# A change to a kernel

A Trainium2 kernel in raw Bass. Each change is traced through the code before it is run; then its result is given, and at the end why.

## The inputs

From the reference program:

~~~python
D_MODEL = 1024
BATCH = 1
SEQ = 256
DEPTH = 2
N_MIXERS = 2
N_A = (DEPTH + 1) // 2
N_B = DEPTH // 2
EPS = 1e-6
MLA_HEADS = 16
MLA_Q_LORA = 384
MLA_KV_LORA = 256
MLA_NOPE = 64
MLA_ROPE = 32
MLA_V = 64
MLA_IN = MLA_Q_LORA + MLA_KV_LORA + MLA_ROPE
ROPE_THETA = 10000.0
Q_BLOCK = 128
HG_HEADS = 8
HG_DK = 128
HG_DV = D_MODEL // HG_HEADS
HG_WIDTH = HG_HEADS * HG_DK
HG_VWIDTH = HG_HEADS * HG_DV
HG_IN = 2 * HG_WIDTH + 2 * HG_VWIDTH
HG_CHUNK = 64
D_FF = 3584
N_EXPERTS = 8
TOP_K = 2
D_FF_EXPERT = 3584
kernel_name = 'hybrid_mla_hgrn2_moe'
_drawn_inputs = setup_inputs
def setup_inputs(seed: int = 0) -> dict:
    key = jax.random.key(seed)
    ks = jax.random.split(key, 26)
    x = jax.random.normal(ks[0], (BATCH, SEQ, D_MODEL), jnp.float32)
    offset = jax.random.randint(ks[1], (BATCH, 1), 0, 1024, dtype=jnp.int32)
    positions = jnp.arange(SEQ, dtype=jnp.int32)[None, :] + offset
    return {
        'x': x,
        'positions': positions,
        'mix_norm': _gain(ks[2], (DEPTH, D_MODEL)),
        'ffn_norm': _gain(ks[3], (DEPTH, D_MODEL)),
        'final_norm': _gain(ks[4], (D_MODEL,)),
        'mla_w_in': _w(ks[5], (N_A, D_MODEL, MLA_IN), D_MODEL),
        'mla_q_norm': _gain(ks[6], (N_A, MLA_Q_LORA)),
        'mla_w_q_up': _w(ks[7], (N_A, MLA_Q_LORA, MLA_HEADS * (MLA_NOPE + MLA_ROPE)), MLA_Q_LORA),
        'mla_kv_norm': _gain(ks[8], (N_A, MLA_KV_LORA)),
        'mla_w_kv_up': _w(ks[9], (N_A, MLA_KV_LORA, MLA_HEADS * (MLA_NOPE + MLA_V)), MLA_KV_LORA),
        'mla_w_o': _w(ks[10], (N_A, MLA_HEADS * MLA_V, D_MODEL), MLA_HEADS * MLA_V),
        'hgrn_w_in': _w(ks[11], (N_B, D_MODEL, HG_IN), D_MODEL),
        'hgrn_lower_bounds': 0.5 * jax.random.normal(ks[12], (DEPTH, HG_WIDTH), jnp.float32),
        'hgrn_out_norm': _gain(ks[13], (N_B, HG_DV)),
        'hgrn_w_o': _w(ks[14], (N_B, HG_VWIDTH, D_MODEL), HG_VWIDTH),
        'ffn_w_gate': _w(ks[15], (N_A, D_MODEL, D_FF), D_MODEL),
        'ffn_w_up': _w(ks[16], (N_A, D_MODEL, D_FF), D_MODEL),
        'ffn_w_down': _w(ks[17], (N_A, D_FF, D_MODEL), D_FF),
        'moe_router': _w(ks[18], (N_B, D_MODEL, N_EXPERTS), D_MODEL),
        'moe_w_gate': _w(ks[19], (N_B, N_EXPERTS, D_MODEL, D_FF_EXPERT), D_MODEL),
        'moe_w_up': _w(ks[20], (N_B, N_EXPERTS, D_MODEL, D_FF_EXPERT), D_MODEL),
        'moe_w_down': _w(ks[21], (N_B, N_EXPERTS, D_FF_EXPERT, D_MODEL), D_FF_EXPERT),
    }
def setup_inputs(seed=0):
    import zlib
    import numpy as np
    out = dict(_drawn_inputs(seed))
    spreads = {}
    factors = {}
    for name, (base, spread) in spreads.items():
        noise = np.random.default_rng([zlib.crc32(name.encode()), seed]).standard_normal(out[name].shape)
        drawn = base * np.exp(spread * noise) if base else spread * noise
        out[name] = __import__('jax').numpy.asarray(drawn.astype(out[name].dtype))
    for name, factor in factors.items():
        out[name] = (out[name] * factor).astype(out[name].dtype)
    return out
~~~

## The kernel

This version passes the check below. Parts that the changes do not touch are left out, as marked.

~~~python
from contextlib import ExitStack
import numpy as np
import concourse.bass as bass
from concourse import mybir
F32 = mybir.dt.float32
F32R = mybir.dt.float32r
I32 = mybir.dt.int32
U32 = mybir.dt.uint32
ALU = mybir.AluOpType
ACT = mybir.ActivationFunctionType
AX = mybir.AxisListType
P = 128
D = 1024
SEQ = 256
TT = SEQ // P
KD = D // P
HALF = 512
EPS = 1e-6
HEADS, NOPE, ROPE, VD = 16, 64, 32, 64
QL, KVL = 384, 256
MLA_IN = QL + KVL + ROPE
QD = NOPE + ROPE
ROPE_THETA = 10000.0
HG, DK, CH = 8, 128, 64
NCH = SEQ // CH
FF = 3584
FB = FF // HALF
E = 8
RAW, SPLIT, CW = 6, 3, 2048
# ... lines 30 to 35 stand in the diff
C_O = C_KVUP + N_KVUP
C_FFN = C_O + N_O
C_DOWN = C_FFN + 4 * FB
# ... lines 39 to 42 left out
MAX_EXTRA = 3
MAX_ITEMS = E + MAX_EXTRA
def dense_chunks(w):
# ... lines 46 to 52 stand in the diff
    for b in range(FB):
        for m in ("ffn_w_gate", "ffn_w_up"):
            out += [rows(w[m][0], 4 * q, 4 * q + 4, b * HALF, (b + 1) * HALF) for q in range(2)]
    out += [rows(w["ffn_w_down"][0], 2 * k, 2 * k + 2) for k in range(2 * FB)]
    for b in (2, 3, 0, 1, 4, 5, 6, 7):
        out += [rows(w["hgrn_w_in"][0], 4 * q, 4 * q + 4, b * HALF, (b + 1) * HALF) for q in range(2)]
# ... lines 59 to 72 left out
def trunk(nc, w, out):
# ... lines 74 to 76 left out
    def sem(name):
        return ctx.enter_context(nc.semaphore(name))
    with ctx:
# ... lines 80 to 87 left out
        ident = sb("ident", [P, P])
        ss = sb("ss", [P, 2 * TT])
        rms = sb("rms", [P, 2 * TT])
        warm = sb("warm", [P, 2])
# ... lines 92 to 94 left out
        rstd = sb("rstd", [P, 2 * TT])
        bank = [ctx.enter_context(nc.psum_tensor(f"bank{i}", [P, HALF], F32)) for i in range(8)]
        raw_loaded = [sem(f"raw_loaded{i}") for i in range(RAW)]
        hi_ready, lo_ready, chunk_used = sem("hi_ready"), sem("lo_ready"), sem("chunk_used")
# ... lines 99 to 109 left out
        const_ready = sem("const_ready")
# ... lines 111 to 115 left out
        def dve_link(ins):
            steps["dve"] += 1
            ins.then_inc(dve_step, 1)
            nc.vector.wait_ge(dve_step, steps["dve"])
# ... lines 120 to 140 left out
        def split_hi(c, base=0, turn=0):
            n = width(c)
            nc.scalar.wait_ge(raw_loaded[c % RAW], turn + 16 * (c // RAW + 1))
            if c >= SPLIT:
                nc.scalar.wait_ge(chunk_used, base + (c - SPLIT + 1))
            nc.scalar.activation(w_hi[:, c % SPLIT, 0:n], w_raw[:, c % RAW, 0:n],
                                 ACT.Copy).then_inc(hi_ready, 1)
        def split_lo(c, base=0):
            n = width(c)
            nc.vector.wait_ge(hi_ready, base + (c + 1))
            nc.vector.tensor_tensor(w_lo[:, c % SPLIT, 0:n], w_raw[:, c % RAW, 0:n],
                                    w_hi[:, c % SPLIT, 0:n].bitcast(F32),
                                    ALU.subtract).then_inc(lo_ready, 1)
        def chunk_here(c, base=0):
            nc.tensor.wait_ge(lo_ready, base + (c + 1))
        def weights(c, k, n0, n1, n):
            return w_hi[:, c % SPLIT, k * n + n0:k * n + n1], w_lo[:, c % SPLIT, k * n + n0:k * n + n1]
        def mm3(o, a, b, start, stop):
            nc.tensor.matmul(o, a[0], b[0], start=start, stop=False)
            nc.tensor.matmul(o, a[0], b[1], start=False, stop=False)
            return nc.tensor.matmul(o, a[1], b[0], start=False, stop=stop)
        def tok(a, k, t):
            return a[0][:, k, t * P:(t + 1) * P], a[1][:, k, t * P:(t + 1) * P]
        hnT = (hnT_hi, hnT_lo)
# ... lines 165 to 172 left out
        def rng(lo, hi):
            return range(lo, hi)
        def warm_sqrt():
            nc.scalar.activation(warm[:, 1:2], warm[:, 0:1], ACT.Sqrt)
        def norm_act(k, t):
            if k == 0:
                nc.scalar.wait_ge(x_loaded[t], 16)
            elif k < 4:
                nc.scalar.wait_ge(h_added, 4 * (k - 1) + 2 * (t + 1))
            nc.scalar.activation(hn[:, t, :], h[:, t, :], ACT.Square,
                                 accum_out=ss[:, t:t + 1]).then_inc(sq_done, 1)
            nc.scalar.wait_ge(ms_ready, TT * k + t + 1)
            nc.scalar.activation(rms[:, t:t + 1], ss[:, t:t + 1], ACT.Sqrt).then_inc(rms_ready, 1)
# ... lines 186 to 198 left out
        def transpose_pe(k, b0, t):
            nc.tensor.wait_ge(hn_ready, TT * k + t + 1)
            for g in range(2):
                for j in range(4):
                    col = (4 * g + j) * P
# ... lines 204 to 208 left out
        def transpose_act(k, b0, t):
            for g in range(2):
                nc.scalar.wait_ge(nT_done, 4 * k + 2 * t + g + 1)
                nc.scalar.activation(hnT_hi[:, 4 * g:4 * g + 4, t * P:(t + 1) * P],
                                     bank4(b0 + 2 * t + g), ACT.Copy).then_inc(nT_hi_ready, 1)
        def transpose_dve(k, b0, t):
            for g in range(2):
                nc.vector.wait_ge(nT_hi_ready, 4 * k + 2 * t + g + 1)
                nc.vector.tensor_tensor(hnT_lo[:, 4 * g:4 * g + 4, t * P:(t + 1) * P],
                                        bank4(b0 + 2 * t + g),
                                        hnT_hi[:, 4 * g:4 * g + 4, t * P:(t + 1) * P].bitcast(F32),
                                        ALU.subtract).then_inc(nT_lo_ready, 1)
        def transposed(k, t, g):
            nc.tensor.wait_ge(nT_lo_ready, 4 * k + 2 * t + g + 1)
        def out_proj_pe(c0, n_chunks, src, b0, before=None, between=None):
            def products(q, t):
                if before:
                    before(q, t)
                for k in range(2):
                    kt = 2 * q + k
# ... lines 229 to 233 left out
            for q in range(n_chunks - 2):
# ... lines 235 to 237 left out
                last.then_inc(chunk_used, 1)
                if between:
                    between(q)
            for t in range(TT):
                for q in (n_chunks - 2, n_chunks - 1):
# ... lines 243 to 245 left out
                    if t == TT - 1:
                        last.then_inc(chunk_used, 1)
                if t == 0:
                    last.then_inc(out_done, 1)
        def residual_dve(stage, t, c_last, b0):
            if t == 0:
                nc.vector.wait_ge(out_done, stage + 1)
            else:
                nc.vector.wait_ge(chunk_used, c_last + 1)
            for n in range(2):
                part = h[:, t, n * HALF:(n + 1) * HALF]
# ... lines 257 to 272 left out
        with ph:
            qg = sb("qg", [P, QL], where=ph)
# ... lines 275 to 285 left out
            cqv = sb("cqv", [P, TT, MLA_IN], where=ph)
            krp = sb("krp", [P, TT, QD], where=ph)
            krT = sb("krT", [P, SEQ], where=ph)
            cT_hi = sb("cT_hi", [P, 5, SEQ], F32R, where=ph)
            cT_lo = sb("cT_lo", [P, 5, SEQ], F32R, where=ph)
            q_sb = sb("q_sb", [P, TT, HEADS * QD], where=ph)
            qT = sb("qT", [QD, HEADS, SEQ], where=ph)
            kT = sb("kT", [QD, HEADS, SEQ], where=ph)
            rt = sb("rt", [P, 4, HEADS * ROPE // 2], where=ph)
            nmax = sb("nmax", [P, 4, TT], where=ph)
            psum_ = sb("prob_sum", [P, 4, TT], where=ph)
            prcp = sb("prcp", [P, 4, TT], where=ph)
# ... lines 298 to 304 stand in the diff
            trig_ready = sem("trig_ready")
            red_ready = sem("red_ready")
            cq_squared = sem("cq_squared")
            krp_ready = sem("krp_ready")
# ... lines 309 to 314 stand in the diff
            cT_lo_ready = sem("cT_lo_ready")
            krT_ready = sem("krT_ready")
            kr_spread = sem("kr_spread")
            q_copied = sem("q_copied")
            q_roped = sem("q_roped")
            kn_done = sem("kn_done")
            kn_copied = sem("kn_copied")
            v_done = sem("v_done")
            v_copied = sem("v_copied")
            qT_done = sem("qT_done")
            qT_copied = sem("qT_copied")
# ... lines 326 to 342 left out
            def _(pool):
                nc.gpsimd.memset(warm[:], 1.0).then_inc(const_ready, 1)
                pool_link(nc.gpsimd.memset(ident[:], 0.0))
                nc.gpsimd.affine_select(out=ident[:], in_=ident[:], compare_op=ALU.not_equal, fill=1.0,
                                        base=0, pattern=[[-1, P]], channel_multiplier=1
                                        ).then_inc(const_ready, 1)
# ... lines 349 to 352 left out
                nc.gpsimd.memset(krp[:], 0.0).then_inc(const_ready, 1)
                pool_link(nc.gpsimd.memset(mask[:], 0.0))
                for b in (0, 2):
                    nc.gpsimd.affine_select(out=mask[:, b * P:(b + 1) * P], in_=mask[:, b * P:(b + 1) * P],
                                            compare_op=ALU.is_ge, fill=NEG, base=0, pattern=[[-1, P]],
                                            channel_multiplier=1).then_inc(const_ready, 1)
                nc.gpsimd.wait_ge(const_ready, 5)
                nc.gpsimd.wait_ge(krT_ready, 1)
                nc.gpsimd.tensor_copy(kT[NOPE:QD, :, :],
                                      krT[NOPE:QD, :].unsqueeze(1).broadcast_to([ROPE, HEADS, SEQ])
                                      ).then_inc(kr_spread, 1)
# ... lines 364 to 386 stand in the diff
                act.wait_ge(const_ready, 3)
                nc.scalar.activation(cos[:], absr[:], ACT.Sin, bias=halfpi[:], scale=-1.0
                                     ).then_inc(trig_ready, 1)
# ... lines 390 to 426 stand in the diff
                    else:
# ... lines 428 to 436 stand in the diff
                                         ACT.Copy).then_inc(qT_copied, 1)
# ... lines 438 to 444 stand in the diff
                    act.wait_ge(probT_done, i + 1)
                    if i >= PT:
                        act.wait_ge(pv_done, i - PT + 1)
                    nc.scalar.activation(probT[:, i % PT, :], bank[2 + i % 2][:, 0:3 * P], ACT.Copy
                                         ).then_inc(probT_copied, 1)
                def o_act(u):
# ... lines 451 to 459 stand in the diff
                    if i % 2 == 0 and i >= 2:
                        o_act(i // 2 - 1)
                o_act(HEADS // 2 - 1)
                split_hi(C_O + 3)
                warm_sqrt()
                split_hi(C_FFN)
            @block.vector
            def _(dve):
# ... lines 468 to 476 left out
                dve.wait_ge(const_ready, 3)
# ... lines 478 to 488 left out
                dve_link(nc.vector.scalar_tensor_tensor(ang[:], absr[:], -p2, turns[:], ALU.mult, ALU.add))
                dve_link(nc.vector.scalar_tensor_tensor(turns[:], absr[:], -p3, ang[:], ALU.mult, ALU.add))
                nc.vector.tensor_scalar(turns[:], turns[:], float(np.float32(np.pi)), -float(np.float32(np.pi)),
# ... lines 492 to 510 stand in the diff
                def rotate(dst, src, t, n):
                    hf = ROPE // 2
                    c = cos[:, t, :].unsqueeze(1).broadcast_to([P, n, hf])
                    s = sin[:, t, :].unsqueeze(1).broadcast_to([P, n, hf])
                    x1, x2 = src[:, :, 0:hf], src[:, :, hf:ROPE]
# ... lines 516 to 518 left out
                    nc.vector.tensor_tensor(tmp[2], x2, c, ALU.mult)
                    dve_link(nc.vector.tensor_tensor(tmp[3], x1, s, ALU.mult))
# ... lines 521 to 541 stand in the diff
                    last = rotate(part, part, t, HEADS)
# ... lines 543 to 569 stand in the diff
                    dve.wait_ge(oT_hi_ready, u + 1)
                    nc.vector.tensor_tensor(hnT_lo[:, u, :], bank[4 + u % 2][:, 0:SEQ],
                                            hnT_hi[:, u, :].bitcast(F32), ALU.subtract
                                            ).then_inc(oT_lo_ready, 1)
                for i in range(3):
# ... lines 575 to 580 stand in the diff
                        scores_dve(i + 3)
                    if i % 2 and i >= 3:
                        o_dve(i // 2 - 1)
                o_dve(HEADS // 2 - 1)
                split_lo(C_O + 3)
                split_lo(C_FFN)
                residual_and_norm_dve(0, C_O + N_O - 1, 0, 4)
            @block.tensor
            def _(pe):
# ... lines 590 to 633 stand in the diff
                    for a in range(2):
                        for k in range(N_KVUP):
                            wk = weights(C_KVUP + k, 0, (2 * u + a) * P, (2 * u + a + 1) * P, 0)
                            last = mm3(bank[6 + u % 2][:, a * SEQ:(a + 1) * SEQ], wk,
                                       (cT_hi[:, 3 + k, :], cT_lo[:, 3 + k, :]), k == 0, k == N_KVUP - 1)
                    last.then_inc(kn_done, 1)
                pe.wait_ge(q_copied, 6)
                for t in range(TT):
                    for n in range(2):
                        for k in range(N_KVUP):
                            wv = [x[:, (C_KVUP + k) % SPLIT, n * 1024:(n + 1) * 1024].rearrange(
                                "p (a b) -> p a b", a=8)[:, :, NOPE:NOPE + VD] for x in (w_hi, w_lo)]
                            last = mm3(bank[2 * t + n][:, :].rearrange("p (a b) -> p a b", a=8),
                                       tok(cT, 3 + k, t), wv, k == 0, k == N_KVUP - 1)
# ... lines 648 to 668 stand in the diff
                    sbank = bank[SB[i % 3]]
                    nc.tensor.matmul(sbank[:, 0:P], qT[:, i, 0:P], kT[:, i, 0:P], start=True, stop=True)
                    nc.tensor.matmul(sbank[:, P:3 * P], qT[:, i, P:SEQ], kT[:, i, :],
                                     start=True, stop=True).then_inc(score_done, 1)
                def prob_transposes(i):
                    pe.wait_ge(prob_ready, i + 1)
                    if i >= 2:
# ... lines 676 to 682 stand in the diff
                    u, r = i // 2, (i % 2) * VD
                    if i % 2 == 0 and u >= 2:
                        pe.wait_ge(oT_lo_ready, u - 1)
                    ob = bank[4 + u % 2]
                    nc.tensor.matmul(ob[r:r + VD, 0:SEQ], v_sb[:, 0, i * VD:(i + 1) * VD],
# ... lines 688 to 695 stand in the diff
                        scores(i + 3)
                    if i:
                        values(i - 1)
                def o_here(q, t):
                    if (q, t) == (0, 1):
                        values(HEADS - 1)
                    pe.wait_ge(oT_lo_ready, 2 * q + 2)
                pe.wait_ge(masked, HEADS)
                out_proj_pe(C_O, N_O, hnT, 0, o_here)
        ph = ExitStack()
        with ph:
# ... lines 707 to 720 left out
            def _(act):
# ... lines 722 to 724 left out
                nc.scalar.activation(rt_hi[:], rt_raw[:], ACT.Copy).then_inc(rt_hi_ready, 1)
                for c in rng(C_FFN + 1, C_FFN + 3):
                    split_hi(c)
                def silu_act(b):
                    act.wait_ge(chunk_used, C_FFN + 4 * b + 2)
# ... lines 730 to 733 left out
                def hid_act(b):
                    for t in range(TT):
                        act.wait_ge(hidT_done, TT * b + t + 1)
                        nc.scalar.activation(hidT_hi[:, 4 * b:4 * b + 4, t * P:(t + 1) * P], bank4(4 + t),
                                             ACT.Copy).then_inc(hidT_hi_ready, 1)
# ... lines 739 to 751 left out
            def _(dve):
# ... lines 753 to 757 left out
                def hid_dve(b):
                    for t in range(TT):
                        dve.wait_ge(silu_ready, TT * b + t + 1)
                        dve.wait_ge(chunk_used, C_FFN + 4 * b + 4)
# ... lines 762 to 765 left out
                def hidT_dve(b):
                    for t in range(TT):
                        dve.wait_ge(hidT_hi_ready, TT * b + t + 1)
                        part = slice(4 * b, 4 * b + 4), slice(t * P, (t + 1) * P)
                        nc.vector.tensor_tensor(hidT_lo[:, part[0], part[1]], bank4(4 + t),
                                                hidT_hi[:, part[0], part[1]].bitcast(F32),
                                                ALU.subtract).then_inc(hidT_lo_ready, 1)
# ... lines 773 to 785 left out
            def _(pe):
                transpose_pe(1, 4, 0)
                def stream(c0, b0):
                    for q in range(2):
                        chunk_here(c0 + q)
                        for t in range(TT):
# ... lines 792 to 794 left out
                            for k in range(4):
                                kt = 4 * q + k
                                last = mm3(bank[b0 + t][:, :], tok(hnT, kt, t),
                                           weights(c0 + q, k, 0, HALF, HALF), kt == 0, kt == KD - 1)
                        last.then_inc(chunk_used, 1)
# ... lines 800 to 827 left out
        with ph:
# ... lines 829 to 894 left out
            def _(pool):
# ... lines 896 to 901 left out
                for t in range(TT):
                    part = amask[:, t * P:(t + 1) * P]
# ... lines 904 to 908 left out
            def _(act):
# ... lines 910 to 918 left out
                nc.scalar.activation(lbs[:], lbt[:], ACT.Exp).then_inc(lbe_ready, 1)
                def evacuate(B):
                    act.wait_ge(chunk_used, C_HG + 2 * B + 2)
# ... lines 922 to 937 left out
                for B in range(8):
# ... lines 939 to 942 left out
                    if B == 3:
                        act.wait_ge(b_ready, 1)
                        nc.scalar.activation(g1[:], g2[:], ACT.Exp).then_inc(eb_ready, 1)
                    if B == 4:
                        act.wait_ge(bl_ready, 1)
                        nc.scalar.activation(g3[:], g3[:], ACT.Exp).then_inc(ebl_ready, 1)
                        last_b = g2[:, :, :].rearrange("p a s -> p (a s)").rearrange(
                            "p (n c) -> p n c", c=CH)[:, :, CH - 1]
                        nc.scalar.activation(dec[:], last_b, ACT.Exp).then_inc(dec_ready, 1)
                    if B == 5:
                        act.wait_ge(qd_ready, 1)
                        nc.scalar.activation(g1[:], g2[:], ACT.Exp, scale=-1.0).then_inc(enb_ready, 1)
# ... lines 955 to 972 left out
                for i in range(HG + 2):
                    if i < HG:
                        act.wait_ge(o_done, i + 1)
                        for t in range(TT):
                            nc.scalar.activation(o_sb[:, t, i * DK:(i + 1) * DK], bank[4 + i % 2][:, t * DK:(t + 1) * DK], ACT.Square,
                                                 accum_out=oss[:, i, t:t + 1]).then_inc(o_squared, 1)
# ... lines 979 to 988 left out
            def _(dve):
# ... lines 990 to 992 left out
                nc.vector.tensor_tensor(lbt[:, 1, :], lbs[:, 1, :], lbm[:], ALU.subtract).then_inc(lbd_ready, 1)
# ... lines 994 to 1004 left out
                def gate_gain(n):
                    for t in range(TT):
                        part = sg[:, t, n * HALF:(n + 1) * HALF].rearrange("p (a n) -> p a n", n=DK)
# ... lines 1008 to 1097 left out
            def _(pe):
                for t in range(TT):
                    transpose_pe(2, 4, t)
                for B in range(8):
# ... lines 1102 to 1117 left out
                    for q in range(2):
# ... lines 1119 to 1121 left out
                        for k in range(4):
                            kt = 4 * q + k
# ... lines 1124 to 1133 left out
                        last.then_inc(chunk_used, 1)
# ... lines 1135 to 1184 left out
                out_proj_pe(C_HGO, 4, hnT, 0, lambda q, t: pe.wait_ge(ohT_lo_ready, 2 * q + 2),
                            lambda q: head_transposes(HG - 2 + q))
        ph = ExitStack()
        with ph:
# ... lines 1189 to 1204 left out
            before = sb("before", [P, P], where=ph)
# ... lines 1206 to 1244 left out
            G, U_, T_, Y, X = (0, 1), 2, 3, (4, 5), (6, 7)
# ... lines 1246 to 1293 left out
            def _(act):
# ... lines 1295 to 1299 left out
                nc.scalar.activation(wts[:, :, 0:1], wts[:, :, 0:1], ACT.Exp).then_inc(e2_ready, 1)
# ... lines 1301 to 1308 left out
                with act.Fori(0, n) as i:
                    base, turn = PER_ITEM * i, TURN * i
                    def silu_of(b):
                        act.wait_ge(chunk_used, base + (C_MOE + (2 if b == 0 else 6 * b)))
# ... lines 1313 to 1315 left out
                    def hT_of(b):
                        act.wait_ge(hT_done, FB * i + (b + 1) + PRIMED)
                        if b >= 2:
                            act.wait_ge(chunk_used, base + (C_MOE + 6 * (b - 1) + 4))
                        else:
                            act.wait_ge(chunk_used, base + C_MOE)
# ... lines 1322 to 1348 left out
            def _(dve):
# ... lines 1350 to 1413 left out
                with dve.Fori(0, n) as i:
# ... lines 1415 to 1426 left out
                    for k in range(AHEAD + 1, PER_ITEM + AHEAD + 1):
# ... lines 1428 to 1442 left out
                        elif k == PER_ITEM + 1:
                            for g in range(2):
                                dve.wait_ge(y_hi_ready, 2 * i + (g + 1))
                                part = slice(g * HALF, (g + 1) * HALF)
# ... lines 1447 to 1450 left out
                            for g in range(2):
                                for t in range(TT):
                                    dve.wait_ge(scattered, 4 * i + (2 * g + t + 1) + PRIMED)
                                    part = h[:, t, g * HALF:(g + 1) * HALF]
# ... lines 1455 to 1460 left out
            def _(pe):
# ... lines 1462 to 1478 left out
                def gather(item_no):
                    pe.wait_ge(onehot_ready, item_no + 1)
                    for g in range(2):
                        for j in range(4):
                            for t in range(TT):
                                col = (4 * g + j) * P
# ... lines 1485 to 1576 left out
~~~

## The check

Each version is built for the chip and then run in the instruction-level simulator with its race detector on. The run must end, and the outputs must be finite and agree with the reference within bounds. A version can fail by a data race, a semaphore race, a deadlock, NaN or inf, wrong values, a read of memory that it has not written, or a refusal by the build. The simulator fills memory that was never written with NaN and refuses most reads of bytes that still belong to an earlier tile.

## Change 1, to the kernel above

~~~diff
--- before.py
+++ after.py
@@ -30,6 +30,7 @@
 AHEAD = 2
 NEG = -1e30
 N_IN, N_QUP, N_KVUP, N_O = 3, 3, 2, 4
+IN_ROWS = ((0, 2), (2, 5), (5, 8))
 C_IN = 0
 C_QUP = C_IN + N_IN
 C_KVUP = C_QUP + N_QUP
@@ -46,7 +47,7 @@
     def rows(m, k0, k1, n0=0, n1=None):
         v = m[k0 * P:k1 * P, :].rearrange("(k p) n -> p k n", p=P)
         return v[:, :, n0:(n1 if n1 is not None else m.shape[1])]
-    out = [rows(w["mla_w_in"][0], 0, 3), rows(w["mla_w_in"][0], 3, 6), rows(w["mla_w_in"][0], 6, 8)]
+    out = [rows(w["mla_w_in"][0], k0, k1) for k0, k1 in IN_ROWS]
     out += [rows(w["mla_w_q_up"][0], k, k + 1) for k in range(3)]
     out += [rows(w["mla_w_kv_up"][0], k, k + 1) for k in range(2)]
     out += [rows(w["mla_w_o"][0], 2 * k, 2 * k + 2) for k in range(4)]
@@ -298,7 +299,12 @@
             v_sb = hn
             PB, PT = 4, 3
             SB = (0, 1, 6)
-            prob = q_sb[:, 0, 0:PB * 3 * P].rearrange("p (a n) -> p a n", a=PB)
+            SPLIT_AT = (3, 6, 9)
+            CT = ((0, 2, 0), (2, 1, 1), (3, 2, 6))
+            prob3 = cqv[:, :, :].rearrange("p t n -> p (t n)")
+            def prob(i, n0, n1):
+                j = i % PB
+                return prob3[:, j * 3 * P + n0:j * 3 * P + n1] if j < 3 else q_sb[:, 0, n0:n1]
             probT = q_sb[:, 1, 0:PT * 3 * P].rearrange("p (a n) -> p a n", a=PT)
             small_loaded = sem("small_loaded")
             rope_ready = sem("rope_ready")
@@ -309,6 +315,9 @@
             krT_done = sem("krT_done")
             cq_ms = sem("cq_ms")
             cq_rms = sem("cq_rms")
+            rc_ready = sem("rc_ready")
+            cq_done = sem("cq_done")
+            q_done = sem("q_done")
             cn_ready = sem("cn_ready")
             cT_done = sem("cT_done")
             cT_hi_ready = sem("cT_hi_ready")
@@ -364,23 +373,23 @@
             @block.scalar
             def _(act):
                 load_gain(0, "mix_norm", 0)
+                act.wait_ge(const_ready, 1)
+                warm_sqrt()
+                for t in range(TT):
+                    norm_act(0, t)
+                split_hi(0)
+                for t in range(TT):
+                    transpose_act(0, 0, t)
                 nc.scalar.dma_start(pos_i[:], w["positions"].rearrange("b (t p) -> p (b t)", p=P),
                                     allow_slow_non_contiguous=True).then_inc(small_loaded, 16)
                 nc.scalar.dma_start(qg[:], w["mla_q_norm"].broadcast_to([P, QL])).then_inc(small_loaded, 16)
                 nc.scalar.dma_start(kvg[:], w["mla_kv_norm"].broadcast_to([P, KVL])
                                     ).then_inc(small_loaded, 16)
+                for c in rng(1, 3):
+                    split_hi(c)
                 load_gain(1, "ffn_norm", 0)
                 nc.scalar.dma_start(rt_raw[:], w["moe_router"][0].rearrange("(k p) e -> p k e", p=P)
                                     ).then_inc(rt_loaded, 16)
-                act.wait_ge(const_ready, 1)
-                warm_sqrt()
-                for t in range(TT):
-                    norm_act(0, t)
-                split_hi(0)
-                for t in range(TT):
-                    transpose_act(0, 0, t)
-                for c in rng(1, 3):
-                    split_hi(c)
                 act.wait_ge(red_ready, 1)
                 nc.scalar.activation(sin[:], turns[:], ACT.Sin).then_inc(trig_ready, 1)
                 act_link(nc.scalar.activation(absr[:], turns[:], ACT.Abs))
@@ -390,37 +399,42 @@
                 warm_sqrt()
                 for c in rng(3, 5):
                     split_hi(c)
+                act.wait_ge(cq_done, 1)
+                for t in range(TT):
+                    nc.scalar.activation(q_sb[:, t, 0:QL], bank[4 + t][:, 0:QL], ACT.Square,
+                                         accum_out=ss[:, 2 * t:2 * t + 1]).then_inc(cq_squared, 1)
+                def cT_act(b):
+                    act.wait_ge(cT_done, b + 1)
+                    k0, n, bk = CT[b]
+                    nc.scalar.activation(cT_hi[:, k0:k0 + n, :],
+                                         bank[bk][:, 0:n * SEQ].rearrange("p (j s) -> p j s", j=n),
+                                         ACT.Copy).then_inc(cT_hi_ready, 1)
+                cT_act(0)
+                cT_act(1)
                 act.wait_ge(chunk_used, C_IN + N_IN)
                 for t in range(TT):
-                    nc.scalar.activation(q_sb[:, t, 0:QL], bank[4 + 2 * t][:, 0:QL], ACT.Square,
-                                         accum_out=ss[:, 2 * t:2 * t + 1]).then_inc(cq_squared, 1)
-                    nc.scalar.activation(q_sb[:, t, QL:QL + KVL], bank[5 + 2 * t][:, 0:KVL], ACT.Square,
+                    nc.scalar.activation(q_sb[:, t, QL:QL + KVL], bank[6 + t][:, 0:KVL], ACT.Square,
                                          accum_out=ss[:, 2 * t + 1:2 * t + 2]).then_inc(cq_squared, 1)
                 act.wait_ge(cq_ms, 1)
                 nc.scalar.activation(rms[:], ss[:], ACT.Sqrt).then_inc(cq_rms, 1)
                 split_hi(5)
-                for b in range(3):
-                    act.wait_ge(cT_done, b + 1)
-                    n = 2 if b < 2 else 1
-                    nc.scalar.activation(cT_hi[:, 2 * b:2 * b + n, :],
-                                         bank[b][:, 0:n * SEQ].rearrange("p (j s) -> p j s", j=n),
-                                         ACT.Copy).then_inc(cT_hi_ready, 1)
                 split_hi(6)
+                cT_act(2)
                 act.wait_ge(krT_done, 1)
-                nc.scalar.activation(krT[NOPE:QD, :], bank[6][NOPE:QD, 0:SEQ], ACT.Copy
+                nc.scalar.activation(krT[NOPE:QD, :], bank[7][NOPE:QD, 0:SEQ], ACT.Copy
                                      ).then_inc(krT_ready, 1)
                 split_hi(7)
-                act.wait_ge(chunk_used, C_QUP + N_QUP)
+                act.wait_ge(q_done, 1)
+                act.wait_ge(rc_ready, 1)
                 for n in range(3):
-                    for t in range(TT):
-                        nc.scalar.activation(q_sb[:, t, n * HALF:(n + 1) * HALF], bank[2 * n + t][:, :],
-                                             ACT.Copy).then_inc(q_copied, 1)
+                    nc.scalar.activation(q_sb[:, 0, n * HALF:(n + 1) * HALF], bank[2 * n][:, :], ACT.Copy,
+                                         scale=rstd[:, 0:1]).then_inc(q_copied, 1)
                 for u in range(HEADS // 2):
                     act.wait_ge(kn_done, u + 1)
                     nc.scalar.activation(kT[0:NOPE, 2 * u:2 * u + 2, :],
                                          bank[6 + u % 2][0:NOPE, :].rearrange("p (a s) -> p a s", a=2),
                                          ACT.Copy).then_inc(kn_copied, 1)
-                split_hi(8)
+                nc.scalar.activation(warm[:, 1:2], warm[:, 0:1], ACT.Exp)
                 for g in range(4):
                     if g < 3:
                         act.wait_ge(v_done, g + 1)
@@ -428,9 +442,7 @@
                         act.wait_ge(chunk_used, C_KVUP + N_KVUP)
                     nc.scalar.activation(v_sb[:, g // 2, (g % 2) * HALF:(g % 2 + 1) * HALF], bank[g][:, :],
                                          ACT.Copy).then_inc(v_copied, 1)
-                for c in rng(9, 11):
-                    split_hi(c)
-                for u in range(HEADS // 2):
+                def qT_act(u):
                     act.wait_ge(qT_done, u + 1)
                     nc.scalar.activation(qT[:, 2 * u:2 * u + 2, :],
                                          bank[4 + u % 2][0:QD, :].rearrange("p (a s) -> p a s", a=2),
@@ -438,7 +450,7 @@
                 def exp_act(i):
                     act.wait_ge(max_ready, i + 1)
                     for t in range(TT):
-                        s = prob[:, i % PB, 0:P] if t == 0 else prob[:, i % PB, P:3 * P]
+                        s = prob(i, 0, P) if t == 0 else prob(i, P, 3 * P)
                         nc.scalar.activation(s, s, ACT.Exp, bias=nmax[:, i % PB, t:t + 1],
                                              accum_out=psum_[:, i % PB, t:t + 1]).then_inc(exp_done, 1)
                 def probT_act(i):
@@ -451,9 +463,15 @@
                     act.wait_ge(pv_done, 2 * u + 2)
                     nc.scalar.activation(hnT_hi[:, u, :], bank[4 + u % 2][:, 0:SEQ], ACT.Copy
                                          ).then_inc(oT_hi_ready, 1)
-                for i in range(3):
-                    exp_act(i)
+                for u in range(HEADS // 2 - 1):
+                    qT_act(u)
+                exp_act(0)
+                qT_act(HEADS // 2 - 1)
+                exp_act(1)
+                exp_act(2)
                 for i in range(HEADS):
+                    if i in SPLIT_AT:
+                        split_hi(C_O + SPLIT_AT.index(i))
                     probT_act(i)
                     if i + 3 < HEADS:
                         exp_act(i + 3)
@@ -492,19 +510,29 @@
                                         ALU.min, ALU.max).then_inc(red_ready, 1)
                 for c in rng(3, 5):
                     split_lo(c)
+                dve.wait_ge(cq_done, 1)
+                for t in range(TT):
+                    nc.vector.tensor_tensor(cqv[:, t, 0:QL], bank[4 + t][:, 0:QL], qg[:], ALU.mult
+                                            ).then_inc(cn_ready, 1)
+                def cT_dve(b):
+                    dve.wait_ge(cT_hi_ready, b + 1)
+                    k0, n, bk = CT[b]
+                    nc.vector.tensor_tensor(cT_lo[:, k0:k0 + n, :],
+                                            bank[bk][:, 0:n * SEQ].rearrange("p (j s) -> p j s", j=n),
+                                            cT_hi[:, k0:k0 + n, :].bitcast(F32), ALU.subtract
+                                            ).then_inc(cT_lo_ready, 1)
+                cT_dve(0)
+                cT_dve(1)
                 dve.wait_ge(cq_squared, 2 * TT)
                 sv = ss[:, :].rearrange("p (t a) -> p a t", a=2)
                 nc.vector.tensor_scalar(sv[:, 0, :], sv[:, 0, :], 1.0 / QL, EPS, ALU.mult, ALU.add)
                 nc.vector.tensor_scalar(sv[:, 1, :], sv[:, 1, :], 1.0 / KVL, EPS, ALU.mult, ALU.add
                                         ).then_inc(cq_ms, 1)
                 dve.wait_ge(cq_rms, 1)
-                dve_link(nc.vector.reciprocal(rstd[:], rms[:]))
-                for t in range(TT):
-                    nc.vector.scalar_tensor_tensor(cqv[:, t, 0:QL], bank[4 + 2 * t][:, 0:QL],
-                                                   rstd[:, 2 * t:2 * t + 1], qg[:], ALU.mult, ALU.mult
-                                                   ).then_inc(cn_ready, 1)
-                for t in range(TT):
-                    nc.vector.scalar_tensor_tensor(cqv[:, t, QL:QL + KVL], bank[5 + 2 * t][:, 0:KVL],
+                nc.vector.reciprocal(rstd[:], rms[:]).then_inc(rc_ready, 1)
+                dve.wait_ge(rc_ready, 1)
+                for t in range(TT):
+                    nc.vector.scalar_tensor_tensor(cqv[:, t, QL:QL + KVL], bank[6 + t][:, 0:KVL],
                                                    rstd[:, 2 * t + 1:2 * t + 2], kvg[:], ALU.mult, ALU.mult
                                                    ).then_inc(cn_ready, 1)
                 dve.wait_ge(trig_ready, 2)
@@ -521,21 +549,19 @@
                     nc.vector.tensor_tensor(dst[:, :, 0:hf], tmp[0], tmp[1], ALU.subtract)
                     return nc.vector.tensor_tensor(dst[:, :, hf:ROPE], tmp[2], tmp[3], ALU.add)
                 for t in range(TT):
-                    kr = bank[5 + 2 * t][:, KVL:KVL + ROPE].rearrange("p (a b) -> p a b", a=1)
+                    kr = bank[6 + t][:, KVL:KVL + ROPE].rearrange("p (a b) -> p a b", a=1)
                     last = rotate(krp[:, t:t + 1, NOPE:QD], kr, t, 1)
                     if t + 1 < TT:
                         dve_link(last)
                 last.then_inc(krp_ready, 1)
                 split_lo(5)
-                for b in range(3):
-                    dve.wait_ge(cT_hi_ready, b + 1)
-                    n = 2 if b < 2 else 1
-                    nc.vector.tensor_tensor(cT_lo[:, 2 * b:2 * b + n, :],
-                                            bank[b][:, 0:n * SEQ].rearrange("p (j s) -> p j s", j=n),
-                                            cT_hi[:, 2 * b:2 * b + n, :].bitcast(F32), ALU.subtract
-                                            ).then_inc(cT_lo_ready, 1)
-                for c in rng(6, 8):
-                    split_lo(c)
+                split_lo(6)
+                cT_dve(2)
+                split_lo(7)
+                dve.wait_ge(chunk_used, C_QUP + N_QUP)
+                for n in range(3):
+                    nc.vector.tensor_scalar(q_sb[:, 1, n * HALF:(n + 1) * HALF], bank[2 * n + 1][:, :],
+                                            rstd[:, 2:3], None, ALU.mult).then_inc(q_copied, 1)
                 dve.wait_ge(q_copied, 6)
                 for t in range(TT):
                     part = q_sb[:, t, :].rearrange("p (a b) -> p a b", a=HEADS)[:, :, NOPE:QD]
@@ -543,27 +569,26 @@
                     if t + 1 < TT:
                         dve_link(last)
                 last.then_inc(q_roped, 1)
-                for c in rng(8, 11):
-                    split_lo(c)
                 def scores_dve(i):
                     dve.wait_ge(score_done, i + 1)
                     if i == 0:
+                        dve.wait_ge(const_ready, 5)
+                    if i == 3:
                         dve.wait_ge(qT_done, HEADS // 2)
-                        dve.wait_ge(const_ready, 5)
                     if i >= PB:
                         dve.wait_ge(probT_done, i - PB + 1)
-                    nc.vector.scalar_tensor_tensor(prob[:, i % PB, :], bank[SB[i % 3]][:, 0:3 * P],
+                    nc.vector.scalar_tensor_tensor(prob(i, 0, 3 * P), bank[SB[i % 3]][:, 0:3 * P],
                                                    float(np.float32(QD ** -0.5)), mask[:],
                                                    ALU.mult, ALU.add).then_inc(masked, 1)
                     dve.wait_ge(masked, i + 1)
-                    nc.vector.tensor_reduce(nmax[:, i % PB, 0:1], prob[:, i % PB, 0:P], AX.X, ALU.max, negate=True)
-                    nc.vector.tensor_reduce(nmax[:, i % PB, 1:2], prob[:, i % PB, P:3 * P], AX.X, ALU.max,
+                    nc.vector.tensor_reduce(nmax[:, i % PB, 0:1], prob(i, 0, P), AX.X, ALU.max, negate=True)
+                    nc.vector.tensor_reduce(nmax[:, i % PB, 1:2], prob(i, P, 3 * P), AX.X, ALU.max,
                                             negate=True).then_inc(max_ready, 1)
                 def probs_dve(i):
                     dve.wait_ge(exp_done, TT * (i + 1))
                     dve_link(nc.vector.reciprocal(prcp[:, i % PB, :], psum_[:, i % PB, :]))
                     for t in range(TT):
-                        s = prob[:, i % PB, 0:P] if t == 0 else prob[:, i % PB, P:3 * P]
+                        s = prob(i, 0, P) if t == 0 else prob(i, P, 3 * P)
                         last = nc.vector.tensor_scalar(s, s, prcp[:, i % PB, t:t + 1], None, ALU.mult)
                     last.then_inc(prob_ready, 1)
                 def o_dve(u):
@@ -575,6 +600,8 @@
                     scores_dve(i)
                 probs_dve(0)
                 for i in range(HEADS):
+                    if i in SPLIT_AT:
+                        split_lo(C_O + SPLIT_AT.index(i))
                     if i + 1 < HEADS:
                         probs_dve(i + 1)
                     if i + 3 < HEADS:
@@ -590,44 +617,61 @@
                 pe.wait_ge(const_ready, 2)
                 transpose_pe(0, 0, 0)
                 transpose_pe(0, 0, 1)
-                for c in range(N_IN):
+                for c, (k0, k1) in enumerate(IN_ROWS):
                     chunk_here(C_IN + c)
-                    tiles = range(3 * c, min(3 * c + 3, KD))
-                    for t in range(TT):
-                        transposed(0, t, tiles[-1] // 4)
-                        for kt in tiles:
-                            for part, (n0, n1) in enumerate(((0, QL), (QL, MLA_IN))):
-                                last = mm3(bank[4 + 2 * t + part][:, 0:n1 - n0], tok(hnT, kt, t),
-                                           weights(c, kt - 3 * c, n0, n1, MLA_IN), kt == 0, kt == KD - 1)
+                    def latents(t, part):
+                        n0, n1 = ((0, QL), (QL, MLA_IN))[part]
+                        transposed(0, t, (k1 - 1) // 4)
+                        for kt in range(k0, k1):
+                            last = mm3(bank[4 + 2 * part + t][:, 0:n1 - n0], tok(hnT, kt, t),
+                                       weights(c, kt - k0, n0, n1, MLA_IN), kt == 0, kt == KD - 1)
+                        return last
+                    if c < N_IN - 1:
+                        for t in range(TT):
+                            for part in range(2):
+                                last = latents(t, part)
+                    else:
+                        for part in range(2):
+                            for t in range(TT):
+                                last = latents(t, part)
+                            if part == 0:
+                                last.then_inc(cq_done, 1)
                     last.then_inc(chunk_used, 1)
-                for b in range(3):
-                    pe.wait_ge(cn_ready, TT if b == 0 else 2 * TT)
-                    for j in range(2 if b < 2 else 1):
+                def c_transposes(b):
+                    k0, n, bk = CT[b]
+                    for j in range(n):
                         for t in range(TT):
-                            col = (2 * b + j) * P
-                            last = nc.tensor.transpose(bank[b][:, j * SEQ + t * P:j * SEQ + (t + 1) * P],
-                                                       cqv[:, t, col:col + P], ident[:])
+                            last = nc.tensor.transpose(bank[bk][:, j * SEQ + t * P:j * SEQ + (t + 1) * P],
+                                                       cqv[:, t, (k0 + j) * P:(k0 + j + 1) * P], ident[:])
                     last.then_inc(cT_done, 1)
+                pe.wait_ge(cn_ready, TT)
+                c_transposes(0)
+                c_transposes(1)
                 cT = (cT_hi, cT_lo)
                 for c in range(N_QUP):
                     chunk_here(C_QUP + c)
-                    pe.wait_ge(cT_lo_ready, 1 if c < 2 else 2)
                     if c == 0:
-                        pe.wait_ge(cT_lo_ready, 3)
+                        pe.wait_ge(cT_lo_ready, 2)
+                        pe.wait_ge(cq_squared, TT)
+                    if c == 2:
                         pe.wait_ge(cn_ready, 2 * TT)
                         pe.wait_ge(krp_ready, 1)
+                        c_transposes(2)
+                        for t in range(TT):
+                            last = nc.tensor.transpose(bank[7][0:QD, t * P:(t + 1) * P], krp[:, t, :], ident[:])
+                        last.then_inc(krT_done, 1)
                     for t in range(TT):
                         for n in range(3):
                             last = mm3(bank[2 * n + t][:, :], tok(cT, c, t),
                                        weights(C_QUP + c, 0, n * HALF, (n + 1) * HALF, HEADS * QD),
                                        c == 0, c == N_QUP - 1)
+                        if (c, t) == (2, 0):
+                            last.then_inc(q_done, 1)
                     last.then_inc(chunk_used, 1)
-                for t in range(TT):
-                    last = nc.tensor.transpose(bank[6][0:QD, t * P:(t + 1) * P], krp[:, t, :], ident[:])
-                last.then_inc(krT_done, 1)
                 chunk_here(C_KVUP + 1)
+                pe.wait_ge(cT_lo_ready, 3)
                 for u in range(HEADS // 2):
-                    if u == 0:
+                    if u == 1:
                         pe.wait_ge(krT_ready, 1)
                     if u >= 2:
                         pe.wait_ge(kn_copied, u - 1)
@@ -648,21 +692,6 @@
                         if (t, n) != (1, 1):
                             last.then_inc(v_done, 1)
                 last.then_inc(chunk_used, 2)
-                pe.wait_ge(q_roped, 1)
-                for u in range(HEADS // 2):
-                    if u >= 2:
-                        pe.wait_ge(qT_copied, u - 1)
-                    for a in range(2):
-                        for t in range(TT):
-                            col = (2 * u + a) * QD
-                            last = nc.tensor.transpose(
-                                bank[4 + u % 2][0:QD, a * SEQ + t * P:a * SEQ + (t + 1) * P],
-                                q_sb[:, t, col:col + QD], ident[:])
-                    last.then_inc(qT_done, 1)
-                pe.wait_ge(kr_spread, 1)
-                pe.wait_ge(kn_copied, HEADS // 2)
-                pe.wait_ge(qT_copied, HEADS // 2)
-                pe.wait_ge(v_copied, 4)
                 def scores(i):
                     if i >= 3:
                         pe.wait_ge(masked, i - 2)
@@ -676,7 +705,7 @@
                         pe.wait_ge(probT_copied, i - 1)
                     for j in range(3):
                         last = nc.tensor.transpose(bank[2 + i % 2][:, j * P:(j + 1) * P],
-                                                   prob[:, i % PB, j * P:(j + 1) * P], ident[:])
+                                                   prob(i, j * P, (j + 1) * P), ident[:])
                     last.then_inc(probT_done, 1)
                 def values(i):
                     pe.wait_ge(probT_copied, i + 1)
@@ -688,8 +717,24 @@
                                      probT[:, i % PT, 0:SEQ], start=True, stop=False)
                     nc.tensor.matmul(ob[r:r + VD, P:SEQ], v_sb[:, 1, i * VD:(i + 1) * VD],
                                      probT[:, i % PT, SEQ:3 * P], start=False, stop=True).then_inc(pv_done, 1)
-                for i in range(3):
-                    scores(i)
+                pe.wait_ge(q_roped, 1)
+                for u in range(HEADS // 2):
+                    if u >= 2:
+                        pe.wait_ge(qT_copied, u - 1)
+                    for a in range(2):
+                        for t in range(TT):
+                            col = (2 * u + a) * QD
+                            last = nc.tensor.transpose(
+                                bank[4 + u % 2][0:QD, a * SEQ + t * P:a * SEQ + (t + 1) * P],
+                                q_sb[:, t, col:col + QD], ident[:])
+                    last.then_inc(qT_done, 1)
+                    if u == HEADS // 2 - 3:
+                        pe.wait_ge(kr_spread, 1)
+                        pe.wait_ge(kn_copied, HEADS // 2)
+                        pe.wait_ge(v_copied, 4)
+                    if u >= HEADS // 2 - 3:
+                        scores(u - (HEADS // 2 - 3))
+                pe.wait_ge(qT_copied, HEADS // 2)
                 for i in range(HEADS):
                     prob_transposes(i)
                     if i + 3 < HEADS:
~~~

### Trace

1. Hunks in order.
- `IN_ROWS` regroups the `mla_w_in` chunks from 3/3/2 to 2/3/3 row tiles.
- `prob` moves to `cqv` (slots 0-2) and `q_sb[:, 0]` (slot 3). `CT` and `SPLIT_AT` are new.
- `rc_ready`, `cq_done` and `q_done` are new semaphores.
- ACT: small DMAs and `load_gain(1)` are issued later, the squares are split in two pairs, `cT_act` is reordered, ACT copies q only for t=0 with a scale, and `qT_act`, `exp_act` and the splits of chunks 8-10 are interleaved.
- DVE: `cqv` q part becomes bank times `qg` without rstd. `cT_dve` is reordered, DVE copies q for t=1, and splits 8-10 move into the head loop.
- PE: latents use banks 4+2*part+t, the transposes use banks 0, 1, 6 and 7, and `scores(0..2)` start inside the qT loop.

2. Chunk shapes. Widths are 2·672=1344, 2016 and 2016, all within CW=2048. PE indexes `kt - k0` and waits `transposed(0, t, (k1 - 1) // 4)`: g=0 for rows 0-1, g=1 for 2-4 and 5-7. `kt == 0` starts each bank in chunk 0, and `kt == KD - 1` stops it in chunk 2. The body of `width(c)` is left out.

3. Moved DMAs. Could DVE wait on `small_loaded` before ACT issues `pos_i`? ACT first needs `ms_ready` and nT_done, which depend on DVE. The DVE lines 468 to 476 are left out, so the position of that wait is unseen. The printed trig code comes after `const_ready, 3` and before `split_lo(3)`, while ACT's red_ready wait follows the new DMA position; those printed lines form no cycle.

4. Latents, chunk 2. Part 0 of t=0,1 finishes banks 4 and 5, then `last.then_inc(cq_done, 1)`; part 1 goes to 6 and 7, then chunk_used reaches 3. ACT: `act.wait_ge(cq_done, 1)` and Square of `bank[4 + t]`. DVE: `dve.wait_ge(cq_done, 1)` and `tensor_tensor(cqv[:, t, 0:QL], bank[4 + t]...)`. Formerly DVE waited `cq_squared, 2 * TT` first. Now ACT and DVE may read bank 4 at the same time. The Trainium skill's PSUM page says that even two reads by ScalarE and VectorE of one bank and quadrant collide on the chip. No semaphore orders this pair. Both accesses only read, however, so no byte depends on the order; whether the simulator's detector reports a read beside a read is not shown by any printed line. This stays open as a real risk.

5. Cross traffic on 4 and 5. PE overwrites them in the q projection (banks 2n+t, n=2). Before it, `pe.wait_ge(cn_ready, TT)` covers the DVE readers and `pe.wait_ge(cq_squared, TT)` the ACT readers. ACT increments `cq_squared` in t order, so 2 means both squares of banks 4 and 5.

6. Transposes. CT(0): cqv columns 0-255 to bank 0; CT(1): 256-383 to bank 1; CT(2): 384-639 to bank 6, 512 columns. Banks 0 and 1 were last read by hnT work, and `transposed` at g=1, t=1 waits nT_lo_ready 4. They are reused by q-up after `cT_lo_ready, 2`. Bank 6 is overwritten after `cn_ready, 2 * TT` and `krp_ready, 1`, which follow the squares through `cq_squared, 2 * TT` on DVE. Bank 7 holds krT; kn u=0 takes bank 6 after `cT_lo_ready, 3`, and u=1 takes bank 7 after `krT_ready, 1`.

7. Scaling. ss columns 2t and 2t+1 give rstd[0], [2] for q and [1], [3] for kv. Since q is linear in cq, applying rstd after the projection is exact apart from rounding. ACT uses `scale=rstd[:, 0:1]` after `rc_ready, 1`, a [128,1] scale as ScalarE accepts. DVE uses `rstd[:, 2:3]` after its own `rc_ready` wait. DVE's later rstd writes follow `q_copied, 6`, which includes ACT's three reads.

8. q copies. `q_done` follows c=2, t=0, so banks 0, 2, 4 are final while PE writes 1, 3, 5. DVE waits chunk_used 6 for 1, 3, 5. The q_sb[:, 1] squares by ACT were ordered to DVE by `cq_squared` 4. Two engines add to `q_copied`, but every wait asks for the total of 6, so no subset can satisfy it.

9. Deadlock over chunks 3-7. `split_hi(3)` and `(4)` need chunk_used 1 and 2; PE gives those before cq_done. Chunk 5 needs 3, given after part 1. DVE does `split_lo(5)` after `krp_ready`, then PE c=2 passes lo_ready 6. `split_hi(6)` needs 4 (chunk 3 used) and precedes `cT_act(2)`; PE's CT(2) needs only chunk 5's lo and krp. `split_hi(7)` needs 5 (chunk 4). PE then finishes c=2 and waits lo_ready 8, given by `split_lo(7)` before DVE's q copies. No circle.

10. The qT and score interleave. At u=5 PE has waited `qT_copied` 4, so heads 0-7 are in qT; it waits `kr_spread`, `kn_copied` 8, `v_copied` 4, then `scores(0)` writes bank 0. At u=6 `scores(1)` uses head 1 and bank 1; at u=7 `scores(2)` uses head 2 and bank 6, whose kn reads are done. ACT runs qT_act 0..6, `exp_act(0)`, `qT_act(7)`. exp_act(0) needs DVE's max, which needs only score_done 1 and const_ready 5, and PE u=7 needs qT_copied 6. It advances. `pe.wait_ge(qT_copied, HEADS // 2)` closes banks 4 and 5 before `values`.

11. prob storage. Slots 0-2 occupy 1152 of cqv's 1344 columns; the last cqv reader, CT(2), precedes score_done 1 in PE order. The PSUM page says matmuls complete in program order. Slot 3 overwrites q_sb[:, 0, 0:384]; `if i == 3: dve.wait_ge(qT_done, HEADS // 2)` closes it. probT writes q_sb[:, 1] after probT_done 1, later than every qT transpose. Reuse at i=4 waits probT_done 1, and i=15 waits 12.

12. Splits 8, 9, 10 at i=3, 6, 9 need chunk_used 6, 7, 8. PE has given 8 by `last.then_inc(chunk_used, 2)`. At i=3 DVE waits hi_ready 9; ACT reaches `split_hi(8)` after exp_act(5) and o_act(0). exp_act(5) needs `scores_dve(5)`, done in DVE trip 2, and o_act(0) needs values(0) and values(1), done by PE by trip 2. At i=9 the same pattern holds with head 11. Trip 15 adds nothing.

13. Weighing. Every write conflict followed is closed, and no cycle appears on printed lines. The open points are the unordered ACT and DVE reads of banks 4 and 5, and the unseen `small_loaded` wait. The riskiest new write is slot 3 over q_sb, closed by the `qT_done` wait. The forecast is a pass, with a PSUM bank conflict on the paired reads as the leading alternative.

Verdict before the run: it passes the check (chance of passing: 60 in 100).

### Result

The version failed with a data race.

~~~text
PsumBankConflict: PSUM bank conflict (core 0): DVE READ(bank4) and the earlier Activation READ(bank4) both use PSUM bank 4, partitions 0-31, and nothing orders them: the earlier instruction is Activation instruction #25 and engine DVE is only synchronized with Activation instructions through #24.
Prior Instruction I-173 : ACT Activation wait:S[cq_done]>=1 out=[dt.float32@q_sb_set:[[3072, 128], [1, 384]], dt.float32@ss_set:[[4, 128], [1, 1]]] in=[dt.float32@bank4_set:[[512, 128], [1, 384]], 0, 1, 0] func=ActivationFunctionType.Square  update:S[cq_squared]++1
Current Instruction I-421 : DVE TensorTensor wait:S[cq_done]>=1 out=[dt.float32@cqv_set:[[1344, 128], [1, 384]]] in=[dt.float32@bank4_set:[[512, 128], [1, 384]], dt.float32@qg_set:[[384, 128], [1, 384]]] op=AluOpType.mult  update:S[cn_ready]++1
~~~

## Trying a fix

Step 4 found this fault: I-173, ACT's Square, and I-421, DVE's `tensor_tensor`, both read bank4 behind `cq_done` alone. DVE is synchronized with Activation only through #24, not #25. DVE has to wait for `cq_squared` of the same t; bank5 has the same slip.

~~~diff
--- before.py
+++ after.py
@@ -513,4 +513,5 @@
                 dve.wait_ge(cq_done, 1)
                 for t in range(TT):
+                    dve.wait_ge(cq_squared, t + 1)
                     nc.vector.tensor_tensor(cqv[:, t, 0:QL], bank[4 + t][:, 0:QL], qg[:], ALU.mult
                                             ).then_inc(cn_ready, 1)
~~~

ACT is the only adder to `cq_squared` and squares bank 4, then bank 5, so counts 1 and 2 close the two reads in turn. Its later increments come after the counted ones, so they do not race with the waits. Both squares need only `cq_done`, before ACT waits for `cT_done`, so no circle forms. The remaining risk is a second conflict further on, in the q copies, the interleaved scores or the moved splits; the printed waits appear to cover them. Chance of passing: 86 in 100.

The patched version passed the check.

The run confirms that the waits order both reads and that the check finds no second fault behind them; it was not run on a chip. The patch cures the fault. It takes away the overlap of ACT and DVE on the same bank, while DVE can still read bank 4 as ACT squares bank 5. A single `dve.wait_ge(cq_squared, TT)` before the loop would also do, with less overlap. The kept `cq_done` wait is now implied by `cq_squared`.

## Why change 1 failed

The deciding rule is from the Trainium skill's PSUM page: two engines must not use one bank and quadrant at once, reads against reads included.

Before the change, DVE's products followed `cq_squared, 2 * TT`, `cq_ms` and `cq_rms`, hence both squares. The change took rstd out of the q product, and with it went the waits that had kept the two readers apart.

A chip would be harmed if the reads overlap: that page measured `PSUM_COLLISION` and wrong data for ScalarE-read with VectorE-read. This kernel on a chip: not run.

The trace in hindsight. Step 4 found the exact pair and kept it as a risk, but gave a false reason against it: "Both accesses only read, however, so no byte depends on the order". That applies a memory-race rule to a bank rule. The PSUM page cited in that same step says colliding reads return wrong data, so bytes do depend on it, and the result counts the PSUM bank conflict as a data race. The lines needed were printed: two `wait_ge(cq_done, 1)` and no wait of either engine on the other's read.

Step 13 then ranked this as an alternative and forecast a pass, though no line closed it. Its other open point, the unseen `small_loaded` wait, was no fault that the runs met; the patched version leaves that code as it is. Step 5 is right, but it orders both readers only against PE's later writes, not against each other.

To carry over. When a change removes a wait between two engines, as when it releases ScalarE and VectorE from the same semaphore, check whether both touch one PSUM bank and quadrant. There, two reads by different engines need an order between them just as a read and a write do.
